# A change to a kernel

A Trainium2 kernel in Tile. Each change is traced through the code before it is run; then its result is given, and at the end why.

## The inputs

From the reference program:

~~~python
D_MODEL = 1024
BATCH = 1
SEQ = 512
DEPTH = 2
MEM_LEN = 256
N_MIXERS = 2
N_RET_LAYERS = (DEPTH + 1) // 2
N_CONV_LAYERS = DEPTH // 2
MIX_WIDTH = 2 * D_MODEL
XATTN_HEADS = 4
XATTN_WIDTH = MIX_WIDTH // 4
XATTN_HEAD_DIM = XATTN_WIDTH // XATTN_HEADS
BRANCH_WIDTH = MIX_WIDTH - XATTN_WIDTH
RET_HEADS = 8
RET_QK_DIM = D_MODEL // RET_HEADS
RET_V_DIM = BRANCH_WIDTH // RET_HEADS
CHUNK = 128
CONV_WIDTH = 31
ROPE_BASE = 10000.0
EPS = 1e-6
RET_IN_WIDTH = 2 * D_MODEL + BRANCH_WIDTH + XATTN_WIDTH + MIX_WIDTH
CONV_IN_WIDTH = 2 * BRANCH_WIDTH + XATTN_WIDTH + MIX_WIDTH
kernel_name = "hybrid_retention_conformer_memxattn"
_drawn_inputs = setup_inputs
def setup_inputs(seed: int = 0) -> dict:
    key = jax.random.key(seed)
    ks = jax.random.split(key, 20)
    f32 = jnp.float32
    nrm = lambda k, shape, scale: jax.random.normal(k, shape, f32) * scale
    x = jax.random.normal(ks[0], (BATCH, SEQ, D_MODEL), f32)
    mem = jax.random.normal(ks[1], (BATCH, MEM_LEN, D_MODEL), f32)
    offset = jax.random.randint(ks[2], (BATCH, 1), 0, 1024, dtype=jnp.int32)
    positions = offset + jnp.arange(SEQ, dtype=jnp.int32)[None, :]
    return {
        "x": x,
        "mem": mem,
        "positions": positions,
        "mem_norm_g": 1.0 + nrm(ks[3], (D_MODEL,), 0.02),
        "w_mem_kv": nrm(ks[4], (D_MODEL, 2 * XATTN_WIDTH), D_MODEL ** -0.5),
        "norm_pre_g": 1.0 + nrm(ks[5], (DEPTH, D_MODEL), 0.02),
        "norm_post_g": 1.0 + nrm(ks[6], (DEPTH, D_MODEL), 0.02),
        "ret_w_in": nrm(ks[7], (N_RET_LAYERS, D_MODEL, RET_IN_WIDTH), D_MODEL ** -0.5),
        "ret_w_out": nrm(ks[8], (N_RET_LAYERS, MIX_WIDTH, D_MODEL), MIX_WIDTH ** -0.5),
        "conv_w_in": nrm(ks[9], (N_CONV_LAYERS, D_MODEL, CONV_IN_WIDTH), D_MODEL ** -0.5),
        "conv_dw_w": nrm(ks[10], (N_CONV_LAYERS, CONV_WIDTH, BRANCH_WIDTH), CONV_WIDTH ** -0.5),
        "conv_dw_b": nrm(ks[11], (N_CONV_LAYERS, BRANCH_WIDTH), 0.02),
        "conv_ln_g": 1.0 + nrm(ks[12], (N_CONV_LAYERS, BRANCH_WIDTH), 0.02),
        "conv_ln_b": nrm(ks[13], (N_CONV_LAYERS, BRANCH_WIDTH), 0.02),
        "conv_w_out": nrm(ks[14], (N_CONV_LAYERS, MIX_WIDTH, D_MODEL), MIX_WIDTH ** -0.5),
    }
def setup_inputs(seed=0):
    import zlib
    import numpy as np
    out = dict(_drawn_inputs(seed))
    spreads = {}
    factors = {'mem_norm_g': 8.0,
     'norm_post_g': 2.702,
     'conv_ln_g': 27.524,
     'conv_ln_b': 27.15,
     'conv_dw_b': 3.322}
    for name, (base, spread) in spreads.items():
        noise = np.random.default_rng([zlib.crc32(name.encode()), seed]).standard_normal(out[name].shape)
        drawn = base * np.exp(spread * noise) if base else spread * noise
        out[name] = __import__('jax').numpy.asarray(drawn.astype(out[name].dtype))
    for name, factor in factors.items():
        out[name] = (out[name] * factor).astype(out[name].dtype)
    return out
~~~

## The kernel

This version passes the check below. Parts that the changes do not touch are left out, as marked.

~~~python
import math
from contextlib import ExitStack
import numpy as np
import concourse.bass as bass
import concourse.tile as tile
from concourse import mybir
from concourse._compat import with_exitstack
F32 = mybir.dt.float32
F32R = mybir.dt.float32r
I32 = mybir.dt.int32
AF = mybir.ActivationFunctionType
ALU = mybir.AluOpType
AX = mybir.AxisListType
PSUM = bass.MemoryType.PSUM
DRAM = bass.MemoryType.DRAM
P = 128
S = 512
NT = S // P
D = 1024
KD = D // P
M = 256
NH = 8
DK = 128
DV = 192
XH = 4
BW = 1536
NB = BW // P
CW = 31
EPS = 1e-6
SCALE = 1.0 / math.sqrt(128.0)
G = 512
GAMMA_LOG = np.log1p(-np.exp2(-5.0 - np.arange(NH, dtype=np.float64)))
CHUNK_DECAY = [float(np.exp(P * g)) for g in GAMMA_LOG]
WARM = 10
DBG = 1
RATE = (2.0, 2.0, 2.0, 2.0, 2.0, 2.0, 2.2, 2.2, 2.0, 2.0)
XA = {0: (0, 7, 13), 1: (4, 11, 19), 2: (9, 17, 25), 3: (15, 23, 30)}
LN = (28, 12, 14, 0, 3)
MAGIC = 12582912.0
TWO_PI = 2.0 * math.pi
def _bits(v, step):
    return round(v / step) * step
PI1 = _bits(TWO_PI, 2.0**-12)
PI2 = _bits(TWO_PI - PI1, 2.0**-24)
PI3 = TWO_PI - PI1 - PI2
def _turns(p):
    from fractions import Fraction
    one = 1 << 260
    def atan_inv(n):
        t = one // n
        s, k, sign = t, 3, -1
        while t:
            t //= n * n
            s += sign * (t // k)
            sign, k = -sign, k + 2
        return s
    pi = 4 * (4 * atan_inv(5) - atan_inv(239))
    f = Fraction((1 << p) * one, 2 * pi)
    f -= f.__floor__()
    if f > Fraction(1, 2):
        f -= 1
    c1 = round(f * 2**12) / 2.0**12
    r = f - Fraction(c1)
    c2 = round(r * 2**24) / 2.0**24
    c3 = float(r - Fraction(c2))
    q = 2.0**-p
    return c1 * q, c2 * q, c3 * q
TA = _turns(22)
TB = _turns(12)
@with_exitstack
def trunk(ctx, tc, x, mem, pos, g_cols, w_mem, post_g, w0, w1, dw_w, dw_b,
          ln_g, ln_b, c_mask, c_xi, c_zeta, c_inv, c_eye, out):
    nc = tc.nc
    ET = mybir.EngineType
    ctx.enter_context(tc.manual_schedule(
        engines={ET.PE, ET.Activation, ET.DVE, ET.Pool, ET.SP}))
    gp = ctx.enter_context(tc.tile_pool(name="gp", bufs=1))
    ps = ctx.enter_context(tc.tile_pool(name="ps", bufs=1, space=PSUM))
    dp = ctx.enter_context(tc.tile_pool(name="dp", bufs=1, space=DRAM))
    uid = [0]
    def nm(s):
        uid[0] += 1
        return f"{s}_{uid[0]}"
    def mm_ps():
        return ps.tile([P, 512], F32, tag="mm", bufs=4, name=nm("mm"))
    def tp_ps():
        return ps.tile([P, 512], F32, tag="tp", bufs=2, name=nm("tp"))
    def acc_ps():
        return ps.tile([P, 512], F32, tag="acc", bufs=2, name=nm("acc"))
    def big(dt, shape):
        return gp.tile(shape, dt, tag="big", bufs=8, name=nm("big"))
    def w4(shape=(P, D), dt=F32):
        return gp.tile(list(shape), dt, tag="w4", bufs=4, name=nm("w4"))
    def tiny(shape):
        return gp.tile(shape, F32, tag="tiny", bufs=32, name=nm("tiny"))
    ident = gp.tile([P, P], F32, name="ident")
    ones = gp.tile([P, P], F32, name="ones")
    nhalf = gp.tile([P, 8], F32, name="nhalf")
    gcols = gp.tile([P, 3, KD], F32, name="gcols")
    mkT = gp.tile([P, XH, M], F32, name="mkT")
    mv = gp.tile([P, 2, XH * P], F32, name="mv")
    taps = gp.tile([P, NB, CW], F32, name="taps")
    cvec = gp.tile([P, 3, NB], F32, name="cvec")
    zeta = gp.tile([P, NH], F32, name="zeta")
    inv = gp.tile([P, 1], F32, name="inv")
    x1d = dp.tile([S, D], F32, name="x1d")
# ... lines 107 to 115 left out
    units += [w1[i] for i in range(w1.shape[0])]
    nu = len(units)
    raws, his, los = {}, {}, {}
    sent = {"dma": 0, "conv": 0, "use": 0, "ahead": 0}
    held = []
    def send(upto):
        for i in range(sent["dma"], min(upto, sent["conv"] + 3, nu)):
            raws[i] = gp.tile([P, 2, G], F32, tag="wraw", bufs=3, name=nm("wraw"))
            nc.sync.dma_start(out=raws[i], in_=units[i].rearrange("p (k c) -> p k c", k=2))
            sent["dma"] = i + 1
    def conv_units(upto):
        for i in range(sent["conv"], min(upto, nu)):
            send(i + 1)
            hi = gp.tile([P, 2, G], F32R, tag="whi", bufs=5, name=nm("whi"))
            lo = gp.tile([P, 2, G], F32R, tag="wlo", bufs=5, name=nm("wlo"))
            raw = raws.pop(i)
            if i == 0:
                for k in range(2):
                    nc.scalar.copy(out=hi[:, k], in_=raw[:, k])
                    nc.vector.tensor_tensor(out=lo[:, k], in0=raw[:, k], in1=hi[:, k].bitcast(F32),
                                            op=ALU.subtract)
            else:
                nc.scalar.copy(out=hi, in_=raw)
            if i == 0:
                pass
            elif i < 12 or 56 <= i < 72 or i in (73, 75, 119, 121) or i > 122:
                nc.vector.tensor_tensor(out=lo, in0=raw, in1=hi.bitcast(F32), op=ALU.subtract)
            else:
                for k in range(2):
                    nc.gpsimd.tensor_tensor(out=lo[:, k], in0=raw[:, k],
                                            in1=hi[:, k].bitcast(F32), op=ALU.subtract)
            his[i], los[i] = hi, lo
            sent["conv"] = i + 1
    def prefetch():
        n = sent["use"]
        base = min(held) if held else n - 1
        conv_units(min(n + sent["ahead"], base + 5))
        send(sent["conv"] + 3)
    def next_unit(hold=False):
        i = sent["use"]
        sent["use"] += 1
        if hold:
            held.append(i)
        conv_units(i + 1)
        prefetch()
        return his.pop(i), los.pop(i)
    def release():
        held.pop(0)
        prefetch()
    filler, gls = [], {}
    def step():
        filler.pop(0)[1]()
    def weave(chunks, sides=(), fill=0.0):
        at = {}
        for pos_, fn in sides:
            at.setdefault(pos_, []).append(fn)
        due = 0.0
        for i, c in enumerate(chunks):
            c()
            due += fill
            for fn in at.pop(i, ()):
                fn()
                due += fill
            if DBG and i == len(chunks) - 1: print("filler", len(filler), due)
            while filler and due >= filler[0][0] and (filler[0][2] is None or filler[0][2] in gls):
                due -= filler[0][0]
                step()
            due = min(due, 2.0)
        assert not at, at
    def split3(dst, lhs, rhs, start, stop):
        (lh, ll), (rh, rl) = lhs, rhs
        nc.tensor.matmul(dst, lh, rh, start=start, stop=False)
        nc.tensor.matmul(dst, lh, rl, start=False, stop=False)
        nc.tensor.matmul(dst, ll, rh, start=False, stop=stop)
    def proj(hT, tok_major, evac, n=S):
        cnt = n // P if tok_major else 4
        acc, unit = [], []
        def chunk(u, a):
            if not acc:
                acc.extend(mm_ps() for _ in range(cnt))
            if a == 0:
                unit[:] = next_unit()
            hi, lo = unit
            for k in range(2):
                kt = 2 * u + k
                hs = hT(kt)
                if tok_major:
                    lhs = tuple(t[:, a * P:(a + 1) * P] for t in hs)
                    split3(acc[a], lhs, (hi[:, k, :], lo[:, k, :]), kt == 0, kt == 7)
                else:
                    lhs = tuple(w[:, k, a * P:(a + 1) * P] for w in (hi, lo))
                    split3(acc[a][:, :n], lhs, hs, kt == 0, kt == 7)
            if u == 3:
                evac(a, acc[a])
        return [lambda u=u, a=a: chunk(u, a) for u in range(4) for a in range(cnt)]
    def proj_halves(hT, evac, tok_major=False):
        acc, us = [], []
        def chunk_tok(a, kh):
            if not acc:
                acc.extend(mm_ps() for _ in range(4))
            for u in (2 * kh, 2 * kh + 1):
                if len(us) <= u:
                    us.append(next_unit(True))
                for kt in (2 * u, 2 * u + 1):
                    split3(acc[a], tuple(t[:, a * P:(a + 1) * P] for t in hT(kt)),
                           tuple(w[:, kt % 2, :] for w in us[u]), kt == 0, kt == 7)
                if a == 3:
                    release()
            if kh:
                evac(a, acc[a])
        if tok_major:
            return [lambda a=a, kh=kh: chunk_tok(a, kh) for a0 in (0, 2) for kh in range(2)
                    for a in (a0, a0 + 1)]
        def chunk(f, u, a):
            if not acc:
                acc.extend(mm_ps() for _ in range(4))
            if len(us) <= u:
                us.append(next_unit(True))
            fs = slice(f * 256, (f + 1) * 256)
            for kt in (2 * u, 2 * u + 1):
                w = tuple(w[:, kt % 2, a * P:(a + 1) * P] for w in us[u])
                split3(acc[a][:, fs], w, tuple(t[:, fs] for t in hT(kt)), kt == 0, kt == 7)
            if f == 1 and u == 3:
                evac(a, acc[a])
            if f == 1 and a == 3:
                release()
        return [lambda f=f, u=u, a=a: chunk(f, u, a)
                for f in range(2) for u in range(4) for a in range(4)]
    def rstd_two(ss):
        v, w, r = tiny([P, 1]), tiny([P, 1]), tiny([P, 1])
        nc.gpsimd.tensor_scalar(out=v, in0=ss[:, 0:1], scalar1=1.0 / D, scalar2=EPS,
                                op0=ALU.mult, op1=ALU.add)
        nc.gpsimd.tensor_scalar(out=w, in0=ss[:, 1:2], scalar1=1.0 / D, scalar2=v,
                                op0=ALU.mult, op1=ALU.add)
        nc.gpsimd.tensor_tensor(out=r, in0=w, in1=nhalf[:, 0:1], op=ALU.pow)
        return r
    def rstd_of(ss, n, width):
        v = tiny([P, width])
        nc.gpsimd.tensor_scalar(out=v, in0=ss, scalar1=1.0 / n, scalar2=EPS,
                                op0=ALU.mult, op1=ALU.add)
        r = tiny([P, width])
        nc.gpsimd.tensor_tensor(out=r, in0=v, in1=nhalf[:, :width], op=ALU.pow)
        return r
    def spread(col, dg, sp):
        for t in range(NT):
            nc.vector.tensor_scalar(out=dg[:, t * P:(t + 1) * P], in0=ident,
                                    scalar1=col[:, t:t + 1], scalar2=None, op0=ALU.mult)
        nc.tensor.matmul(sp, ones, dg, start=True, stop=True)
        return sp
    def bcast(row, n):
        return row.rearrange("(o n) -> o n", o=1).broadcast_to([P, n])
    def sum_squares(xt, junk):
        ss = tiny([P, 1])
        nc.scalar.activation(out=junk, in_=xt, func=AF.Square, accum_out=ss)
        return ss
    def transp(pt, xs, kp, ts_=(0, 1)):
        for t in ts_:
            for k in range(2):
                kt = 2 * kp + k
                nc.tensor.transpose(pt[:, (2 * k + t) * P:(2 * k + t + 1) * P],
                                    xs[t][:, kt * P:(kt + 1) * P], ident)
    def split_T(pt, kp, gcol, dst):
        for k in range(2):
            kt = 2 * kp + k
            hi, lo = dst(kt)
            src = pt[:, k * 256:(k + 1) * 256]
            nc.scalar.activation(out=hi, in_=src, func=AF.Copy, scale=gcol[:, kt:kt + 1])
        for k in range(2):
            kt = 2 * kp + k
            hi, lo = dst(kt)
            src = pt[:, k * 256:(k + 1) * 256]
            nc.vector.scalar_tensor_tensor(out=lo, in0=src, scalar=gcol[:, kt:kt + 1],
                                           in1=hi.bitcast(F32), op0=ALU.mult, op1=ALU.subtract)
    def transpose_split(xs, kp, gcol, dst):
        pt = tp_ps()
        transp(pt, xs, kp)
        split_T(pt, kp, gcol, dst)
    def normed(xt):
        xn = w4()
        r = rstd_of(sum_squares(xt, xn), D, 1)
        nc.vector.tensor_scalar(out=xn, in0=xt, scalar1=r, scalar2=None, op0=ALU.mult)
        return xn
    def make_hT():
        h = [[big(F32R, [P, 4, S]) for _ in range(2)] for _ in range(2)]
        def dst(half):
            return lambda kt: tuple(h[kt // 4][i][:, kt % 4, half * 256:(half + 1) * 256]
                                    for i in range(2))
        def get(kt):
            return tuple(h[kt // 4][i][:, kt % 4, :] for i in range(2))
        return dst, get
# ... lines 306 to 315 left out
    def x_load(half):
        xt = big(F32, [P, 2, D])
        nc.sync.dma_start(out=xt, in_=x[half * 256:(half + 1) * 256, :]
                          .rearrange("(t p) d -> p t d", p=P))
        xp.append(xt)
    warm = mm_ps()
    for i in range(WARM):
# ... lines 323 to 327 left out
    def mem_rstd():
        for t in range(2):
            mr[t] = rstd_of(sum_squares(mts[t], w4()), D, 1)
    kks = {}
    def evac_k(a, acc):
        kks[a] = w4([P, G])
        nc.scalar.activation(out=kks[a], in_=acc, func=AF.Copy, scale=mr[a])
    def mk_T(a):
        pt = tp_ps()
        for h in range(XH):
            nc.tensor.transpose(pt[:, h * P:(h + 1) * P], kks[a][:, h * P:(h + 1) * P], ident)
        nc.vector.tensor_copy(out=mkT[:, :, a * P:(a + 1) * P],
                              in_=pt.rearrange("p (h n) -> p h n", h=XH))
    def evac_v(a, acc):
        nc.scalar.activation(out=mv[:, a, :], in_=acc, func=AF.Copy, scale=mr[a])
# ... lines 343 to 351 left out
    def x_norm(half):
        xs[half] = [normed(xp[half][:, t, :]) for t in range(2)]
# ... lines 354 to 358 left out
    def xattn(xq, gx, yx):
        pes, pTs = {}, {}
        def scores(t):
            mx, nb = tiny([P, XH]), tiny([P, XH])
            scs = []
            for hp in range(2):
                sc = tp_ps()
                scs.append(sc)
                for j in range(2):
                    h = 2 * hp + j
# ... lines 369 to 371 left out
                nc.vector.reduce_max(out=mx[:, hs], in_=sc.rearrange("p (a b) -> p a b", a=2),
                                     axis=AX.X)
                nc.vector.tensor_scalar(out=nb[:, hs], in0=mx[:, hs], scalar1=-SCALE, scalar2=None,
                                        op0=ALU.mult)
            pes[t] = scs, nb
        def exps(t):
            scs, nb = pes[t]
            pe, sm = w4([P, XH, M]), tiny([P, XH])
            for h in range(XH):
                nc.scalar.activation(out=pe[:, h, :],
                                     in_=scs[h // 2][:, (h % 2) * M:(h % 2 + 1) * M],
                                     func=AF.Exp, bias=nb[:, h:h + 1], scale=SCALE,
                                     accum_out=sm[:, h:h + 1])
            pes[t] = pe, sm
        def probs(t):
            pe, sm = pes[t]
            ri = tiny([P, XH])
            nc.vector.reciprocal(out=ri, in_=sm)
            for h in range(XH):
                nc.scalar.activation(out=pe[:, h, :], in_=pe[:, h, :], func=AF.Copy,
                                     scale=ri[:, h:h + 1])
            pes[t] = pe
        def p_T(t):
            pe, pT = pes.pop(t), w4([P, 2, XH, P])
            pTs[t] = pT
            for m in range(2):
                pt = tp_ps()
                for h in range(XH):
                    nc.tensor.transpose(pt[:, h * P:(h + 1) * P], pe[:, h, m * P:(m + 1) * P], ident)
                nc.scalar.copy(out=pT[:, m], in_=pt.rearrange("p (h n) -> p h n", h=XH))
        def av(t):
            pT, po = pTs.pop(t), tp_ps()
            for h in range(XH):
                for m in range(2):
                    nc.tensor.matmul(po[:, h * P:(h + 1) * P], mv[:, m, h * P:(h + 1) * P],
                                     pT[:, m, h, :], start=m == 0, stop=m == 1)
            tok = slice(t * P, (t + 1) * P)
            g = gx[:, :, tok]
            nc.vector.tensor_tensor(out=g, in0=po.rearrange("p (h n) -> p h n", h=XH), in1=g,
                                    op=ALU.mult)
            nc.scalar.copy(out=yx[0][:, :, tok], in_=g)
        def yx_lo(t):
            tok = slice(t * P, (t + 1) * P)
            nc.vector.tensor_tensor(out=yx[1][:, :, tok], in0=gx[:, :, tok],
                                    in1=yx[0][:, :, tok].bitcast(F32), op=ALU.subtract)
        def sides(at):
            out = []
            for t, (s, p, a) in at.items():
                out += [(s, scores, t), (s + 1, exps, t), (s + 3, probs, t), (p, p_T, t),
                        (a, av, t), (a + 2, yx_lo, t)]
            return [(pos_, lambda fn=fn, t=t: fn(t)) for pos_, fn, t in out]
        return sides
    def part_of(sides, n):
        return [(pos_ - 16 * n, fn) for pos_, fn in sides if pos_ // 16 == n]
    def evac_copy(dst):
        return lambda a, acc: nc.scalar.copy(out=dst[:, a, :], in_=acc)
    def evac_silu(dst):
        return lambda a, acc: nc.scalar.activation(out=dst[:, a, :], in_=acc, func=AF.Silu)
    def out_proj(yT, layer, res, finish, junk, sides, mids=()):
        gpo = gp.tile([P, D], F32, tag="gb", bufs=1, name=nm("gpo"))
        nc.sync.dma_start(out=gpo, in_=bcast(post_g[layer], D))
        ss = [tiny([P, 2]) for _ in range(NT)]
        hold, acc, w = {}, [], []
        def mms(t, j, w):
            k = j % 2
            split3(acc[t], tuple(y[:, t * P:(t + 1) * P] for y in yT(j)),
                   (w[0][:, k, :], w[1][:, k, :]), j == 0, j == 15)
        def sumsq(t, half):
            nc.scalar.activation(out=junk(), in_=acc[t], func=AF.Square,
                                 accum_out=ss[t][:, half:half + 1])
        def lead(half, u, t):
            if u == 0 and t == 0:
                acc[:] = [mm_ps() for _ in range(NT)]
            if t == 0:
                w[:] = next_unit()
            for j in (2 * u, 2 * u + 1):
                mms(t, j, w)
            if u == 7:
                if "o0" not in hold:
                    wide = gp.tile([P, 3, NT, G], F32, tag="wide", bufs=1, name=nm("o0"))
                    hold["o0"] = wide[:, 0]
                    hold["xr"] = wide[:, 1:].rearrange("p a t c -> p (a t c)") \
                                            .rearrange("p (t d) -> p t d", t=NT)
                    nc.sync.dma_start(out=hold["xr"], in_=res.rearrange("(t p) d -> p t d", p=P))
                sumsq(t, 0)
                nc.vector.tensor_tensor(out=hold["o0"][:, t, :], in0=acc[t], in1=gpo[:, :G],
                                        op=ALU.mult)
        def last(t, part):
            if t == 0:
                hold[part] = next_unit(True)
            for j in range(8 + 2 * part, 10 + 2 * part):
                mms(t, j, hold[part])
            if t == NT - 1:
                held.pop(0)
            if part < 3:
                return
# ... lines 468 to 471 left out
        def post(t):
            y, r = hold["xr"][:, t, :], hold["r", t]
            for src, cs in ((hold["o0"][:, t, :], slice(0, G)), (hold["og", t], slice(G, D))):
                nc.vector.scalar_tensor_tensor(out=y[:, cs], in0=src, scalar=r,
                                               in1=y[:, cs], op0=ALU.mult, op1=ALU.add)
            finish(t, y)
        weave([lambda u=u, t=t: lead(0, u, t) for u in range(8) for t in range(NT)], sides)
        weave([lambda u=u, t=t: lead(1, u, t) for u in range(4) for t in range(NT)])
        weave([lambda t=t, p_=p_: last(t, p_) for t in range(NT) for p_ in range(4)],
              [(4 * t + 4, lambda t=t: post(t)) for t in range(NT - 1)] + list(mids))
        return lambda: post(NT - 1)
    def split_y(dst, j, src, lo_engine):
        yh, yl = dst[0][j], dst[1][j]
        nc.scalar.copy(out=yh, in_=src)
        lo_engine.tensor_tensor(out=yl, in0=src, in1=yh.bitcast(F32), op=ALU.subtract)
    def y_pair():
        return [[t[:, j, :] for j in range(4)] for t in (big(F32R, [P, 4, S]), big(F32R, [P, 4, S]))]
    with tc.tile_pool(name="l0", bufs=1) as lp:
        def w2(tag, bufs, shape=(P, S)):
            return lp.tile(list(shape), F32, tag=tag, bufs=bufs, name=nm(tag))
        cosT = lp.tile([P, S], F32, name="cosT")
        sinT = lp.tile([P, S], F32, name="sinT")
# ... lines 494 to 497 left out
        def rope_tables():
            pool = [w4([P, 4, 256]) for _ in range(2)]
            ang, tot, a, w, sn, cs, n = (pool[i // 4][:, i % 4, :] for i in range(7))
            def ts(o, i, a, b, op0, op1):
                nc.vector.tensor_scalar(out=o, in0=i, scalar1=a, scalar2=b, op0=op0, op1=op1)
            def stt(o, i, a, j, op1=ALU.add):
                nc.vector.scalar_tensor_tensor(out=o, in0=i, scalar=a, in1=j, op0=ALU.mult, op1=op1)
            def rnd(o, i, scale):
                ts(o, i, scale, MAGIC, ALU.mult, ALU.add)
                ts(o, o, MAGIC, 1.0, ALU.subtract, ALU.mult)
            nc.vector.tensor_copy(out=ang, in_=posi)
            nc.vector.tensor_scalar(out=ang, in0=ang, scalar1=inv, scalar2=None, op0=ALU.mult)
            for i, (pw, cs_) in enumerate(((22, TA), (12, TB))):
                rnd(a, ang, 2.0**-pw)
# ... lines 512 to 516 left out
                if i == 0:
                    stt(tot, a, cs_[2], w)
                else:
                    stt(w, a, cs_[2], w)
                    nc.vector.tensor_tensor(out=tot, in0=tot, in1=w, op=ALU.add)
# ... lines 522 to 530 left out
            pi = float(np.nextafter(np.float32(math.pi), np.float32(0)))
            ts(ang, ang, pi, -pi, ALU.min, ALU.max)
            nc.scalar.activation(out=sn, in_=ang, func=AF.Sin)
            nc.scalar.activation(out=cs, in_=ang, func=AF.Sin, scale=0.5)
            nc.vector.tensor_tensor(out=cs, in0=cs, in1=cs, op=ALU.mult)
            ts(cs, cs, -2.0, 1.0, ALU.mult, ALU.add)
            for hf in range(2):
# ... lines 538 to 542 left out
                ts(sinT[64:128, tok], sn[src], -1.0, 1.0, ALU.mult, ALU.mult)
        xq, gx = big(F32, [P, XH, S]), None
        yx = None
        vb = gp.tile([P, NT, BW], F32, tag="wide", bufs=1, name="vb")
        def evac_vb(c):
            return lambda t, acc: nc.scalar.copy(out=vb[:, t, c * G:(c + 1) * G], in_=acc)
# ... lines 549 to 555 left out
        yx = [big(F32R, [P, XH, S]) for _ in range(2)]
        xa = xattn(xq, gx, yx)({0: (1, 7, 11), 1: (9, 15, 19), 2: (17, 23, 27), 3: (25, 31, 34)})
        weave(proj(hT, True, evac_vb(1)), part_of(xa, 0))
        weave(proj(hT, True, evac_vb(2)), part_of(xa, 1))
        def rope(src, tag):
            a = w2("ra", 2)
            b = w2("rb", 2)
            nc.vector.tensor_tensor(out=a, in0=src, in1=cosT, op=ALU.mult)
            nc.vector.tensor_tensor(out=b[0:64], in0=src[64:128], in1=sinT[64:128], op=ALU.mult)
            nc.vector.tensor_tensor(out=b[64:128], in0=src[0:64], in1=sinT[0:64], op=ALU.mult)
            o = w2(tag, 2)
            nc.gpsimd.tensor_tensor(out=o, in0=a, in1=b, op=ALU.add)
            return o
        qk, mxs = {}, {}
        def evac_qk(g):
            def evac(a, acc):
                qk[2 * g + a // 2, a % 2] = rope(acc, "qk"[a % 2])
            return evac
        def load_mx(g):
            mx = mxs[g] = w2("mx", 2, [P, 2, 2, P])
            for i, c in enumerate((c_mask, c_xi)):
                nc.sync.dma_start(out=mx[:, i], in_=c[:, 2 * g * P:(2 * g + 2) * P]
                                  .rearrange("p (h n) -> p h n", h=2))
        def head(h, at):
# ... lines 580 to 595 left out
            def keys():
                k = qk[h, 1]
                kp = tp_ps()
                for c in range(NT - 1):
                    cc = slice(c * P, (c + 1) * P)
                    nc.tensor.transpose(kp[:, cc], k[:, cc], ident)
                kz = hold["kz"] = w2("kz", 1, [P, 3 * P])
                nc.scalar.activation(out=kz, in_=kp[:, :3 * P], func=AF.Copy,
                                     scale=zeta[:, h:h + 1])
            def state(cs):
                st = hold.setdefault("st", [])
                up = tp_ps()
                for c in cs:
# ... lines 609 to 611 left out
                for c in cs:
                    ud = up[:, (c % 2) * 256:(c % 2) * 256 + DV]
                    s_ = lp.tile([P, DV], F32, tag="st", bufs=4, name=nm("st"))
                    if c == 0:
                        nc.vector.tensor_copy(out=s_, in_=ud)
                    else:
                        nc.vector.scalar_tensor_tensor(out=s_, in0=st[-1], scalar=CHUNK_DECAY[h],
                                                       in1=ud, op0=ALU.mult, op1=ALU.add)
                    st.append(s_)
            def outs(cs):
                if cs[0] == 0:
# ... lines 623 to 625 left out
                for c in cs:
                    od = op[:, (c % 2) * 256:(c % 2) * 256 + DV]
                    nc.tensor.matmul(od, hold["sT"][:, c, :], vb[:, c, vs], start=True, stop=c == 0)
                    if c:
                        nc.tensor.matmul(od, hold["qx"][:, c - 1, :], hold["st"][c - 1],
                                         start=False, stop=True)
                    ops.append(od)
                for c in cs:
                    bs = tiny([P, 6])
# ... lines 635 to 643 left out
            def norm():
                mvs, ops, r = hold["mvs"], hold["ops"], hold["r"]
                for c in range(NT):
                    nc.vector.tensor_scalar(out=vb[:, c, vs], in0=ops[c], scalar1=mvs[:, c, 0:1],
                                            scalar2=r[:, c:c + 1], op0=ALU.subtract, op1=ALU.mult)
            parts = ((0, score), (1, keys), (3, lambda: state((0, 1))), (4, lambda: state((2,))),
                     (5, lambda: outs((0, 1))), (6, lambda: outs((2, 3))), (7, norm))
            return [(at + pos_, fn) for pos_, fn in parts]
        def head_sides(g):
            nxt_ = [(4, lambda: load_mx(g + 1))] if g < 3 else []
            return nxt_ + head(2 * g, 1) + head(2 * g + 1, 8)
        weave(proj(hT, False, evac_qk(0)), part_of(xa, 2) + [(8, lambda: load_mx(0))])
        for g in range(1, 4):
            weave(proj(hT, False, evac_qk(g)), head_sides(g - 1))
        def evac_gate(c):
            def evac(t, acc):
                sg = w2("ra", 2)
                nc.scalar.activation(out=sg, in_=acc, func=AF.Silu)
                vv = vb[:, t, c * G:(c + 1) * G]
                nc.vector.tensor_tensor(out=vv, in0=vv, in1=sg, op=ALU.mult)
            return evac
        ym = {}
        def y_T(ct):
            def go():
                c, j = ct // 4, ct % 4
                if j == 0:
                    ym[c] = y_pair()
                pt = tp_ps()
                for t in range(NT):
                    nc.tensor.transpose(pt[:, t * P:(t + 1) * P], vb[:, t, ct * P:(ct + 1) * P],
                                        ident)
                split_y(ym[c], j, pt, nc.vector)
            return go
# ... lines 677 to 679 left out
        def yT0(j):
            if j >= 4:
                return tuple(s[j % 4] for s in ym[j // 4 - 1])
            return tuple(s[:, j, :] for s in yx)
        nxt = {}
        def fin0(t, y):
            if t == 0:
                nxt["dst"], nxt["get"] = make_hT()
            nc.sync.dma_start(out=x1d[t * P:(t + 1) * P, :], in_=y)
            nxt["y", t] = y
        def sq(t):
            y = nxt["y", t]
            nxt[t] = w4()
            ss = tiny([P, 2])
            for i in range(2):
                cs = slice(i * G, (i + 1) * G)
                nc.scalar.activation(out=nxt[t][:, cs], in_=y[:, cs], func=AF.Square,
                                     accum_out=ss[:, i:i + 1])
            nxt["r", t] = rstd_two(ss)
        def scale(t):
            nc.vector.tensor_scalar(out=nxt[t], in0=nxt["y", t], scalar1=nxt["r", t],
                                    scalar2=None, op0=ALU.mult)
        def x1_T(kp):
            transpose_split([nxt[0], nxt[1]], kp, gcols[:, 2], nxt["dst"](0))
        post3 = out_proj(yT0, 0, x, fin0, lambda: w2("ra", 2),
                         [(2 * i, y_T(4 + i)) for i in range(8)],
                         [(13 + kp, lambda kp=kp: x1_T(kp)) for kp in range(3)]
                         + [(4 * t + i, lambda t=t, f=f: f(t))
                            for t in range(3) for i, f in ((5, sq), (6, scale))])
        hT = nxt["get"]
    with tc.tile_pool(name="l1", bufs=1) as lp:
        def w2(tag, bufs, shape=(P, S)):
            return lp.tile(list(shape), F32, tag=tag, bufs=bufs, name=nm(tag))
        PR = 5
        PAD = CW - 1
        NOFFS = [[0, 0], [5, 5], [6, 6], [7, 7], [9, 9], [10, 10]]
        cy = gp.tile([P, NB, S], F32, tag="wide", bufs=1, name="cy")
        def evac_ug(g):
            keep = {}
            def evac(a, acc):
                if a % 2 == 0:
                    keep["u"] = acc
                    return
                gl = lp.tile([P, PAD + S], F32, tag="gl", bufs=8, name=nm("gl"))
                nc.gpsimd.memset(gl[:, :PAD], 0.0)
                nc.scalar.activation(out=gl[:, PAD:], in_=acc, func=AF.Sigmoid)
                nc.vector.tensor_tensor(out=gl[:, PAD:], in0=keep["u"], in1=gl[:, PAD:],
                                        op=ALU.mult)
                gls[2 * g + a // 2] = gl
            return evac
        parts, accs = {}, {}
        def product(ct, k):
            gl, tap = gls[ct], taps[:, ct, k:k + 1]
            if k == 0:
                parts[ct] = w2("part", 2)
                nc.scalar.activation(out=parts[ct], in_=gl[:, k:k + S], func=AF.Identity,
                                     scale=tap, bias=cvec[:, 0, ct:ct + 1])
                return
            pr = w2("pr", PR)
            nc.scalar.activation(out=pr, in_=gl[:, k:k + S], func=AF.Copy, scale=tap)
            nc.gpsimd.tensor_tensor(out=parts[ct], in0=parts[ct], in1=pr, op=ALU.add)
        def tap_sum(ct, k, noff):
            if k == noff:
                accs[ct] = acc_ps()
            gl, ac, tap = gls[ct], accs[ct], taps[:, ct, k:k + 1]
            o = cy[:, ct, :] if k == CW - 1 else ac
            if k == 0:
                nc.vector.tensor_scalar(out=o, in0=gl[:, k:k + S], scalar1=tap,
                                        scalar2=cvec[:, 0, ct:ct + 1], op0=ALU.mult, op1=ALU.add)
                return
            nc.vector.scalar_tensor_tensor(
                out=o, in0=gl[:, k:k + S], scalar=tap,
                in1=parts[ct] if k == noff else ac, op0=ALU.mult, op1=ALU.add)
        def products(g):
            return [(0, lambda ct=2 * g + j, k=k: product(ct, k), 2 * g + j)
                    for k in range(max(NOFFS[g])) for j in range(2) if k < NOFFS[g][j]]
        def tap_sums(g):
            return [(1, lambda ct=2 * g + j, k=k: tap_sum(ct, k, NOFFS[g][j]), 2 * g + j)
                    for k in range(CW) for j in range(2) if k >= NOFFS[g][j]]
        def merge(a, b, stop=0.9):
            out, m = [], 0
            for i, f in enumerate(a):
                out.append(f)
                while m < len(b) and (i + 1) / len(a) >= stop * (m + 1) / len(b):
                    out.append(b[m])
                    m += 1
            return out + b[m:]
        late = {}
        def x1_T2():
            late["pt"] = [tp_ps(), tp_ps(), acc_ps(), acc_ps()]
            for kp in range(4):
                transp(late["pt"][kp], [nxt[2], None], kp, (0,))
        def x1_T3():
            for kp in range(4):
                transp(late["pt"][kp], [None, nxt[3]], kp, (1,))
                split_T(late["pt"][kp], kp, gcols[:, 2], nxt["dst"](1))
        NM = NB - 4
        ln = {}
        def gather(key, tile_):
            if key not in ln:
                ln[key] = tile_
                return
            if key + "s" not in ln:
                ln[key + "s"] = w2("sum", 1)
                nc.gpsimd.tensor_tensor(out=ln[key + "s"], in0=ln[key], in1=tile_, op=ALU.add)
                return
            nc.gpsimd.tensor_tensor(out=ln[key + "s"], in0=ln[key + "s"], in1=tile_, op=ALU.add)
        summed = []
        def done(g):
            summed.append(g)
            if g < 4:
                for ct in (2 * g, 2 * g + 1):
                    gather("ysum", cy[:, ct, :])
        def shift(ct):
            z = cy[:, ct, :]
            nc.vector.tensor_tensor(out=z, in0=z, in1=ln["m0s"], op=ALU.subtract)
        def square(ct):
            sq = w2("pr", PR)
            nc.scalar.activation(out=sq, in_=cy[:, ct, :], func=AF.Square)
            return sq
        def m0_mean():
            if DBG: print("m0", len(filler), len(summed))
            while len(summed) < NM // 2:
                step()
            m0 = tp_ps()
            nc.tensor.matmul(m0, ones, ln["ysums"], start=True, stop=True)
            ln["m0s"] = w2("m0", 1)
            nc.scalar.mul(out=ln["m0s"], in_=m0, mul=1.0 / (NM * P))
            ln["sq"] = []
            at = filler.index(mark) if mark in filler else 0
            rest, tail = filler[:at], [f for f in filler[at:] if f is not mark]
            more = [f for ct in range(NM) for f in moments(ct)]
            late = moments(NM) + moments(NM + 1) + [(0, late_mean, None)]
            n = len(more) * len(rest) // (len(rest) + len(tail))
            filler[:] = merge(rest, more[:n]) + merge(tail, more[n:] + late)
        mark = (0, lambda: None, None)
        def moments(ct):
            return [(1, lambda: shift(ct), None), (0, lambda: gather("dsum", square(ct)), None)]
        def late_mean():
            ln["d2"] = w2("part", 2)
            nc.gpsimd.tensor_tensor(out=ln["d2"], in0=cy[:, NM, :], in1=cy[:, NM + 1, :],
                                    op=ALU.add)
        def proj_conv(g):
            return proj(hT, False, evac_ug(g))
        R = RATE
        sent["ahead"] = 1
        weave(proj_halves(hT, evac_ug(0)),
              [(0, lambda: x1_T(3)), (2, post3), (4, x1_T2), (5, lambda: sq(3)), (7, lambda: scale(3)), (9, x1_T3)])
        sent["ahead"] = 3
        filler.extend(tap_sums(0)[:30])
        weave(proj_conv(1), fill=R[0])
        while filler:
            step()
        filler.extend(merge(tap_sums(0)[30:], products(1)))
        filler.append((0, lambda: done(0), None))
        weave(proj_conv(2), fill=R[1])
        for g in range(1, 3):
            filler.extend(merge(tap_sums(g), products(g + 1)))
            filler.append((0, lambda g=g: done(g), None))
        xq = big(F32, [P, XH, S])
        weave(proj(hT, False, evac_copy(xq)), fill=R[2])
        weave(proj_conv(3), fill=R[3])
        weave(proj_conv(4), fill=R[4])
        for g in range(3, 4):
            filler.extend(merge(tap_sums(g), products(g + 1)))
            filler.append((0, lambda g=g: done(g), None))
        gx = big(F32, [P, XH, S])
        weave(proj(hT, False, evac_silu(gx)), fill=R[5])
        yx = [big(F32R, [P, XH, S]) for _ in range(2)]
        xa = xattn(xq, gx, yx)(XA)
        weave(proj_conv(5), part_of(xa, 0), R[6])
        filler.extend(merge(tap_sums(4), products(5)))
        filler.append(mark)
        filler.extend(tap_sums(5))
        gates = [None] * 3
        def gate(c, sides, fill):
            if c < 2:
                g = big(F32, [P, 4, S])
                gates[c] = [g[:, j, :] for j in range(4)]
            else:
                gates[c] = [lp.tile([P, PAD + S], F32, tag="gl", bufs=8, name=nm("g2"))[:, :S]
                            for _ in range(4)]
            weave(proj(hT, False, lambda a, acc: nc.scalar.activation(
                out=gates[c][a], in_=acc, func=AF.Silu)), sides, fill)
        def ln_ready():
            if DBG: print("ready", len(filler))
            while filler:
                step()
            for ct in (NB - 2, NB - 1):
                shift(ct)
                ln["sq"].append(square(ct))
            nc.vector.tensor_tensor(out=ln["d2"], in0=cy[:, NB - 2, :], in1=ln["d2"], op=ALU.add)
            nc.vector.tensor_tensor(out=ln["d2"], in0=cy[:, NB - 1, :], in1=ln["d2"], op=ALU.add)
        def ln_sums():
            el, vr = tp_ps(), tp_ps()
            for i, sq in enumerate([ln["dsums"]] + ln["sq"]):
                nc.tensor.matmul(vr[0:1, :], ones[:, 0:1], sq, start=i == 0, stop=i == 2)
            nc.tensor.matmul(el, ones, ln["d2"], start=True, stop=True)
            es = ln["es"] = w2("m0", 1)
            nc.scalar.mul(out=es, in_=el, mul=1.0 / BW)
            e2 = w2("pr", PR)
            nc.vector.scalar_tensor_tensor(out=e2[0:1, :], in0=es[0:1, :], scalar=-float(BW),
                                           in1=es[0:1, :], op0=ALU.mult, op1=ALU.mult)
            vrow = ln["vrow"] = w2("pr", PR)
            nc.vector.tensor_tensor(out=vrow[0:1, :], in0=vr[0:1, :], in1=e2[0:1, :], op=ALU.add)
            for ct in range(3):
                centre(ct)
        def centre(ct):
            z = cy[:, ct, :]
            nc.vector.tensor_tensor(out=z, in0=z, in1=ln["es"], op=ALU.subtract)
        def ln_cols():
            vcol = tp_ps()
            for t in range(NT):
                nc.tensor.matmul(vcol[:, t:t + 1], ln["vrow"][0:1, t * P:(t + 1) * P],
                                 ones[0:1, 0:1], start=True, stop=True)
            vs_ = tiny([P, NT])
            nc.vector.tensor_copy(out=vs_, in_=vcol[:, :NT])
            ln["r"] = rstd_of(vs_, BW, NT)
        def ln_spread():
            ln["rb"] = spread(ln["r"], w2("pr", PR), acc_ps())
        ym = {}
        def z_norm(ct):
            z = cy[:, ct, :]
            if ct > 2:
                centre(ct)
            nc.vector.tensor_tensor(out=z, in0=z, in1=ln["rb"], op=ALU.mult)
            nc.scalar.activation(out=z, in_=z, func=AF.Silu, scale=cvec[:, 1, ct:ct + 1],
                                 bias=cvec[:, 2, ct:ct + 1])
        def z_gate(ct):
            c, j = ct // 4, ct % 4
            z = cy[:, ct, :]
            nc.vector.tensor_tensor(out=z, in0=z, in1=gates[c][j], op=ALU.mult)
            if ct in (0, 4):
                ym[c] = y_pair()
            if ct == 8:
                lo = big(F32R, [P, 4, S])
                ym[c] = [[], [lo[:, i, :] for i in range(4)]]
            if ct >= 8:
                ym[c][0].append(lp.tile([P, PAD + S], F32R, tag="gl", bufs=8,
                                        name=nm("yh"))[:, :S])
            split_y(ym[c], j, z, nc.gpsimd)
        def z_step(ct):
            if ct < NB:
                z_norm(ct)
            if ct:
                z_gate(ct - 1)
        mean_at = [[(LN[0] - 16 * c, m0_mean)] if LN[0] // 16 == c else [] for c in range(2)]
        gate(0, part_of(xa, 1) + mean_at[0], R[7])
        gate(1, part_of(xa, 2) + mean_at[1], R[8])
        gate(2, [(LN[1], ln_ready), (LN[2], ln_sums)], R[9])
        def fin1(t, y):
            nc.sync.dma_start(out=out[t * P:(t + 1) * P, :], in_=y)
        def yT1(j):
            if j >= 4:
                return tuple(s[j % 4] for s in ym[j // 4 - 1])
            return tuple(s[:, j, :] for s in yx)
        out_proj(yT1, 1, x1d, fin1, lambda: w2("pr", PR),
                 [(LN[3], ln_cols), (LN[4], ln_spread)]
                 + [(LN[4] + (i + 1) // 2, lambda i=i: z_step(i)) for i in range(NB + 1)])()
def _units(w, cols):
    k = w.shape[0]
    g = np.ascontiguousarray(w[:, cols]) if cols is not None else w
    n = g.shape[1] // G
    return g.reshape(k // 256, 2, P, n, G).transpose(3, 0, 2, 1, 4).reshape(n * (k // 256), P, 2 * G)
def _pairs(a, b, n):
    return [c for i in range(2 * n) for base in (a, b) for c in range(base + P * i, base + P * i + P)]
def kernel(**inputs):
    import concourse.bacc as bacc
    from concourse.bass_utils import run_bass_kernel_spmd
    a = {k: np.asarray(v) for k, v in inputs.items()}
    r_ = lambda s, e: list(range(s, e))
    cols0 = (r_(2048, 2560) + r_(3584, 4096) + r_(5632, 6144) + r_(2560, 3584) + _pairs(0, 1024, 4)
             + r_(4096, 5632))
    ug = _pairs(0, 1536, 6)
    cols1 = ug[:1536] + r_(3072, 3584) + ug[1536:2560] + r_(5120, 5632) + ug[2560:] + r_(3584, 5120)
    rows = r_(1536, 2048) + r_(0, 1536)
    w0 = np.concatenate([_units(a["ret_w_in"][0], cols0), _units(a["ret_w_out"][0][rows], None)])
    w1 = np.concatenate([_units(a["conv_w_in"][0], cols1), _units(a["conv_w_out"][0][rows], None)])
    idx = np.arange(P, dtype=np.float64)
    rel = idx[None, :] - idx[:, None]
    mask = np.where(rel[:, None, :] >= 0,
                    SCALE * np.exp(np.maximum(rel, 0)[:, None, :] * GAMMA_LOG[None, :, None]), 0.0)
    xi = np.broadcast_to(np.exp((idx[None, None, :] + 1) * GAMMA_LOG[None, :, None]), (P, NH, P))
    zeta = SCALE * np.exp((P - 1 - idx[:, None]) * GAMMA_LOG[None, :])
    inv = (10000.0 ** (-np.arange(64, dtype=np.float64) / 64)).astype(np.float32)
    chan = lambda v: np.ascontiguousarray(v.reshape(NB, P).T)
    host = {
# ... lines 967 to 969 left out
        "g_cols": np.concatenate([v.reshape(KD, P).T for v in (a["mem_norm_g"], *a["norm_pre_g"])], 1),
        "w_mem": _units(a["w_mem_kv"], None),
        "post_g": a["norm_post_g"],
        "w0": w0,
# ... lines 974 to 980 left out
        "c_zeta": zeta.astype(np.float32),
        "c_inv": np.concatenate([inv, inv])[:, None],
        "c_eye": np.eye(P, dtype=np.float32),
    }
    host = {k: np.ascontiguousarray(v) for k, v in host.items()}
    nc = bacc.Bacc("TRN2", target_bir_lowering=False, num_devices=1)
    aps = [nc.dram_tensor(f"in_{k}", v.shape, mybir.dt.from_np(v.dtype), kind="ExternalInput").ap()
           for k, v in host.items()]
    o = nc.dram_tensor("out_0", (S, D), F32, kind="ExternalOutput").ap()
# ... lines 990 to 994 left out
~~~

## The check

Each version is built for the chip and then run in the instruction-level simulator with its race detector on. The run must end, and the outputs must be finite and agree with the reference within bounds. A version can fail by a data race, a semaphore race, a deadlock, NaN or inf, wrong values, a read of memory that it has not written, or a refusal by the build. The simulator fills memory that was never written with NaN and refuses most reads of bytes that still belong to an earlier tile. Tile gives a tile its slot at its first write; tiles of one tag take their slots in the order in which the code first writes them, while other ready work may be reordered; a deadlock over slots is found when the kernel is built. The race detector takes semaphore waits and drains, with what follows from them, as order. Queue order serves between TensorE's matmuls and transposes, except in the row-tile case below; on another engine it does not order a compute instruction's write after an earlier compute instruction's read, whatever the distance. It also counts as data races, when nothing orders them, two engines on one PSUM bank and 32-partition quadrant, reads included; two matmuls from different row tiles of one tiling mode into one bank and quadrant; and two Pool instructions in which different Q7 cores both read or both write the same 16 partitions, the cores being counted from each operand's start partition. A wait on an engine's compute instruction covers its earlier compute instructions. Most reads of SBUF or PSUM bytes last written under another tensor's name are refused, padding included.

## Change 1, to the kernel above

~~~diff
--- before.py
+++ after.py
@@ -33,9 +33,10 @@
 CHUNK_DECAY = [float(np.exp(P * g)) for g in GAMMA_LOG]
 WARM = 10
 DBG = 1
-RATE = (2.0, 2.0, 2.0, 2.0, 2.0, 2.0, 2.2, 2.2, 2.0, 2.0)
+RATE = (1.9, 1.9, 1.9, 1.9, 1.9, 1.9, 1.7, 1.7, 1.9, 1.9)
 XA = {0: (0, 7, 13), 1: (4, 11, 19), 2: (9, 17, 25), 3: (15, 23, 30)}
-LN = (28, 12, 14, 0, 3)
+OFFLOAD = 1.0
+LN = (4, 12, 14, 0, 3)
 MAGIC = 12582912.0
 TWO_PI = 2.0 * math.pi
 def _bits(v, step):
@@ -162,25 +163,31 @@
     def release():
         held.pop(0)
         prefetch()
-    filler, gls = [], {}
+    filler, offload, gls, accs, hooks = [], [], {}, {}, []
     def step():
         filler.pop(0)[1]()
     def weave(chunks, sides=(), fill=0.0):
         at = {}
-        for pos_, fn in sides:
-            at.setdefault(pos_, []).append(fn)
-        due = 0.0
+        for pos_, fn, *cost in sides:
+            at.setdefault(pos_, []).append((fn, *cost, 0.0))
+        due = more = 0.0
         for i, c in enumerate(chunks):
             c()
             due += fill
-            for fn in at.pop(i, ()):
+            for fn, cost, *_ in at.pop(i, ()):
                 fn()
-                due += fill
+                due += fill * cost
+            for hook in hooks:
+                hook()
             if DBG and i == len(chunks) - 1: print("filler", len(filler), due)
             while filler and due >= filler[0][0] and (filler[0][2] is None or filler[0][2] in gls):
                 due -= filler[0][0]
                 step()
             due = min(due, 2.0)
+            more = min(more + OFFLOAD, 2.0) if fill else 0.0
+            while offload and more >= 1 and offload[0][2] in gls and offload[0][2] - 2 in accs:
+                more -= 1
+                offload.pop(0)[1]()
         assert not at, at
     def split3(dst, lhs, rhs, start, stop):
         (lh, ll), (rh, rl) = lhs, rhs
@@ -417,12 +424,12 @@
         def sides(at):
             out = []
             for t, (s, p, a) in at.items():
-                out += [(s, scores, t), (s + 1, exps, t), (s + 3, probs, t), (p, p_T, t),
-                        (a, av, t), (a + 2, yx_lo, t)]
-            return [(pos_, lambda fn=fn, t=t: fn(t)) for pos_, fn, t in out]
+                out += [(s, scores, t, 1.0), (s + 1, exps, t, 0.0), (s + 3, probs, t, 0.0),
+                        (p, p_T, t, 0.7), (a, av, t, 1.3), (a + 2, yx_lo, t, 0.0)]
+            return [(pos_, lambda fn=fn, t=t: fn(t), cost) for pos_, fn, t, cost in out]
         return sides
     def part_of(sides, n):
-        return [(pos_ - 16 * n, fn) for pos_, fn in sides if pos_ // 16 == n]
+        return [(pos_ - 16 * n, fn, cost) for pos_, fn, cost in sides if pos_ // 16 == n]
     def evac_copy(dst):
         return lambda a, acc: nc.scalar.copy(out=dst[:, a, :], in_=acc)
     def evac_silu(dst):
@@ -727,7 +734,7 @@
                                         op=ALU.mult)
                 gls[2 * g + a // 2] = gl
             return evac
-        parts, accs = {}, {}
+        parts = {}
         def product(ct, k):
             gl, tap = gls[ct], taps[:, ct, k:k + 1]
             if k == 0:
@@ -740,6 +747,8 @@
             nc.gpsimd.tensor_tensor(out=parts[ct], in0=parts[ct], in1=pr, op=ALU.add)
         def tap_sum(ct, k, noff):
             if k == noff:
+                while any(f[2] == ct for f in offload):
+                    offload.pop(0)[1]()
                 accs[ct] = acc_ps()
             gl, ac, tap = gls[ct], accs[ct], taps[:, ct, k:k + 1]
             o = cy[:, ct, :] if k == CW - 1 else ac
@@ -784,9 +793,15 @@
                 nc.gpsimd.tensor_tensor(out=ln[key + "s"], in0=ln[key], in1=tile_, op=ALU.add)
                 return
             nc.gpsimd.tensor_tensor(out=ln[key + "s"], in0=ln[key + "s"], in1=tile_, op=ALU.add)
-        summed = []
+        summed = {}
+        def mean_hook():
+            if 3 in summed:
+                summed[3] += 1
+                if summed[3] == LN[0]:
+                    m0_mean()
+        hooks.append(mean_hook)
         def done(g):
-            summed.append(g)
+            summed[g] = 0
             if g < 4:
                 for ct in (2 * g, 2 * g + 1):
                     gather("ysum", cy[:, ct, :])
@@ -799,8 +814,6 @@
             return sq
         def m0_mean():
             if DBG: print("m0", len(filler), len(summed))
-            while len(summed) < NM // 2:
-                step()
             m0 = tp_ps()
             nc.tensor.matmul(m0, ones, ln["ysums"], start=True, stop=True)
             ln["m0s"] = w2("m0", 1)
@@ -826,31 +839,24 @@
         weave(proj_halves(hT, evac_ug(0)),
               [(0, lambda: x1_T(3)), (2, post3), (4, x1_T2), (5, lambda: sq(3)), (7, lambda: scale(3)), (9, x1_T3)])
         sent["ahead"] = 3
-        filler.extend(tap_sums(0)[:30])
+        for g in range(6):
+            offload.extend(products(g))
+            filler.extend(tap_sums(g))
+            if g < 4:
+                filler.append((0, lambda g=g: done(g), None))
+            if g == 4:
+                filler.append(mark)
         weave(proj_conv(1), fill=R[0])
-        while filler:
-            step()
-        filler.extend(merge(tap_sums(0)[30:], products(1)))
-        filler.append((0, lambda: done(0), None))
         weave(proj_conv(2), fill=R[1])
-        for g in range(1, 3):
-            filler.extend(merge(tap_sums(g), products(g + 1)))
-            filler.append((0, lambda g=g: done(g), None))
         xq = big(F32, [P, XH, S])
         weave(proj(hT, False, evac_copy(xq)), fill=R[2])
         weave(proj_conv(3), fill=R[3])
         weave(proj_conv(4), fill=R[4])
-        for g in range(3, 4):
-            filler.extend(merge(tap_sums(g), products(g + 1)))
-            filler.append((0, lambda g=g: done(g), None))
         gx = big(F32, [P, XH, S])
         weave(proj(hT, False, evac_silu(gx)), fill=R[5])
         yx = [big(F32R, [P, XH, S]) for _ in range(2)]
         xa = xattn(xq, gx, yx)(XA)
         weave(proj_conv(5), part_of(xa, 0), R[6])
-        filler.extend(merge(tap_sums(4), products(5)))
-        filler.append(mark)
-        filler.extend(tap_sums(5))
         gates = [None] * 3
         def gate(c, sides, fill):
             if c < 2:
@@ -923,9 +929,8 @@
                 z_norm(ct)
             if ct:
                 z_gate(ct - 1)
-        mean_at = [[(LN[0] - 16 * c, m0_mean)] if LN[0] // 16 == c else [] for c in range(2)]
-        gate(0, part_of(xa, 1) + mean_at[0], R[7])
-        gate(1, part_of(xa, 2) + mean_at[1], R[8])
+        gate(0, part_of(xa, 1), R[7])
+        gate(1, part_of(xa, 2), R[8])
         gate(2, [(LN[1], ln_ready), (LN[2], ln_sums)], R[9])
         def fin1(t, y):
             nc.sync.dma_start(out=out[t * P:(t + 1) * P, :], in_=y)
~~~

### Trace

1. Hunks, in order.
- RATE drops to 1.9 or 1.7. OFFLOAD is new. LN[0] goes from 28 to 4.
- `offload`, `accs`, `hooks` become trunk-level. `weave` gains a side cost, a hook call and an `offload` loop that emits `product` (tags "part", "pr").
- `sides` and `part_of` carry 3-tuples.
- `tap_sum` flushes `offload` before `acc_ps()` (tag "acc").
- `summed` becomes a dict and `mean_hook` calls `m0_mean` (tags "tp", "m0"). The flush loop in `m0_mean` goes.
- All `tap_sums` and `products` are queued at once, with `done(0..3)` and `mark`. `mean_at` goes.

2. Do the tuples unpack? `(fn, *cost, 0.0)` gives `(fn, 0.0)` for a 2-tuple side and `(fn, cost, 0.0)` for a 3-tuple; `for fn, cost, *_` takes both. Every printed `part_of` call receives `xa`. Lines 549 to 555 and 677 to 679 are left out. In layer 0 `offload` and `hooks` are empty. No shape or engine changes, so there is no new operand.

3. Queue sizes, from NOFFS and CW = 31. Tap sums per group: 62, 52, 50, 48, 44, 42. Products: 0, 10, 12, 14, 18, 20. Each weave with a `fill` has 16 chunks; in that of `proj_conv(g)`, `gls[2g]` appears at chunk 13 and `gls[2g+1]` at chunk 15. At 1.9, 16 × 1.9 = 30.4 gives 30 steps per weave.

4. Weaves by hand.
- `proj_conv(1)`: 30 of group 0. `product(2,0)` at chunk 13; `(3,0)` and `(2,1)` at 15.
- `proj_conv(2)`: 60 of 62. The other 7 group-1 products run at chunks 0 to 6. `product(4,0)` is held, since 2 is not in `accs`.
- xq weave: chunk 1 ends group 0, runs `done(0)` and `tap_sum(2,5)`. 28 of group 1; all 12 group-2 products.
- `proj_conv(3)`: 24 end group 1; group 2 starts at chunk 13 (26.6), 6 steps. 3 group-3 products.
- `proj_conv(4)`: 36 of 50; 11 products end group 3.
- gx weave: 14 end group 2, then 16 of group 3, starting at chunk 7 (15.2). 10 of 18 group-4 products.
- `proj_conv(5)` at 1.7: side costs total 6.7. The cumulative budget is 29.58 at chunk 12, 33.49 at 13 and 38.59 at 15. The last 8 group-4 products run at chunks 0 to 7. The 32 remaining steps of group 3, `done(3)` and `tap_sum(8,9)` are reached at chunk 13. 6 of group 4; 3 group-5 products.
Every product of a group precedes its first tap sum, so the flush pops nothing and cannot look up a missing `gls` key.

5. Tag "part", bufs 2. Can `parts[ct] = w2("part", 2)` be written while two others are live? The last reader of `parts[ct-2]` is `tap_sum(ct-2, noff)`, which sets `accs[ct-2]` and emits the read in one call. The guard `offload[0][2] - 2 in accs` therefore places the write of `parts[4]` after the read of `parts[2]`, and that of `parts[11]` after the read of `parts[9]`. For ct 2 and 3 the tag is empty. The slot wait points back in code order.

6. When does `m0_mean` run? Hooks precede the filler loop, so `summed[3]` is 1 at chunk 14, 2 at chunk 15, 3 at chunk 0 of `gate(0)` and 4 at chunk 1. All four `done` calls have fed `ln["ysums"]` by then, which replaces the removed loop. The counter equals 4 once; later weaves, `out_proj` included, only raise it. `ln["sq"]` and `ln["m0s"]` exist long before `ln_ready`.

7. Tag "tp", bufs 2, at the new place of `m0 = tp_ps()`. `scores(3)` takes both slots at position 15 and holds them until `exps(3)` at position 16, chunk 0 of `gate(0)`. A hook firing between the two would wait on a later ScalarE read. It fires at position 17, after `p_T(2)`, whose two tiles are read by `nc.scalar.copy` inside the same call. `m0` is read at once by `nc.scalar.mul`. The Trainium skill, in "PSUM — Partial Sum Buffer", warns that two engines on one bank and quadrant collide; here the matmul, then the ScalarE read, form a tracked dependency on one tile.

8. The merge. Chunk 0 of `gate(0)` took one step, so `rest` = 37, `tail` = 42, n = 16 × 37 // 79 = 7. `shift(0..7)` follow `done(3)`, so `cy[:, 0..7]` is written and gathered. `shift(8)` is item 10 of 14 in the tail, after 27 tail steps; `cy[:, 8]` and `cy[:, 9]` were finished in `rest`. `late_mean` comes after 38 tail steps, behind both shifts. Its `w2("part", 2)` follows `tap_sum(10,10)` and `tap_sum(11,10)`, the first two tail entries, so both slots are released. Tag "sum", bufs 1: `dsums` is first written after the `m0` matmul read `ysums`.

9. Tag "pr", bufs 5. `gather("dsum", square(0))` keeps that tile until the second gather. The merge puts square 0 after 10 `rest` steps and one shift, cumulative step 12, chunk 5 (11.9 at chunk 4, 13.6 at 5). Square 1 is at cumulative step 23, chunk 9 (19.89, then 23.8). Chunks 5 to 8 emit four products, each taking a "pr" tile. Square 1 is thus the fifth tile after square 0. In a strict ring it would need the slot of its own co-operand. Is the allocation a ring? Tile takes slots from the tag's free pool. Tag "big", bufs 8, shows this in unchanged lines: after four `hT` tiles, `xq`, `gx` and two `yx`, the tile of `gate(0)` is the ninth, and `hT` is still read by `gate(1)` and `gate(2)`, so it takes the freed `xq` slot. Here each product tile is released by its Pool add, emitted straight after it. At most square 0 stays pinned, which leaves four slots for square 1.

10. Remaining tags. "acc": a group's two accumulators are taken only after the previous group's `k = 30` steps, by filler order. "gl", bufs 8: `gls[8]`, `gls[9]` need two frees and group 0 is done; `gls[10]`, `gls[11]` come after groups 1 and 2. The last group-5 product runs at chunk 0 of `gate(1)`; the tail begins near chunk 4 there. `while filler: step()` in `ln_ready` drains the few steps left before `shift(10)`. The removed blocks held no explicit waits. The taps summed per channel and the statistics are unchanged.

11. Weighing. No certain fault was found. The riskiest new access is the write of square 1 into tag "pr" while square 0 is pinned; it is closed by the Pool add after each `pr = w2("pr", PR)` with free-slot allocation. Next is the early `parts[ct]` write, closed by `offload[0][2] - 2 in accs`. A deadlock over slots is the residual risk. The version is expected to pass.

Verdict before the run: it passes the check (chance of passing: 82 in 100).

### Result

The version passed the check.

## Why change 1 passed

A near version deadlocked:

~~~text
DeadlockException: Deadlock detected!
Tile wraw_764_4268 (needed by I-4269, InstDMACopy from kernel.py::125) is waiting for a slot of tag 'wraw' of pool 'gp' (bufs=3); all of that tag's slots are held by wraw_739_4117, wraw_744_4162, wraw_749_4207.
Tile mm_760_4261 (needed by I-4288, InstMatmult from kernel.py::194) is waiting for a slot of tag 'mm' of pool 'ps' (bufs=4); all of that tag's slots are held by mm_730_4065, mm_731_4066, mm_758_4259, mm_759_4260.
Tile part_753_4242 (needed by I-4243, InstActivation from kernel.py::742) is waiting for a slot of tag 'part' of pool 'l1' (bufs=2); all of that tag's slots are held by part_724_4036, part_726_4058.
[cut]
~~~

From that version to this one:

~~~diff
--- before.py
+++ after.py
@@ -34,7 +34,7 @@
 WARM = 10
 DBG = 1
-RATE = (2.0, 2.0, 2.0, 2.0, 2.0, 2.0, 2.2, 2.2, 2.0, 2.0)
+RATE = (1.9, 1.9, 1.9, 1.9, 1.9, 1.9, 1.7, 1.7, 1.9, 1.9)
 XA = {0: (0, 7, 13), 1: (4, 11, 19), 2: (9, 17, 25), 3: (15, 23, 30)}
-OFFLOAD = 0.55
+OFFLOAD = 1.0
 LN = (4, 12, 14, 0, 3)
 MAGIC = 12582912.0
@@ -164,5 +164,5 @@
         held.pop(0)
         prefetch()
-    filler, offload, gls, hooks = [], [], {}, []
+    filler, offload, gls, accs, hooks = [], [], {}, {}, []
     def step():
         filler.pop(0)[1]()
@@ -186,5 +186,5 @@
             due = min(due, 2.0)
             more = min(more + OFFLOAD, 2.0) if fill else 0.0
-            while offload and more >= 1 and offload[0][2] in gls:
+            while offload and more >= 1 and offload[0][2] in gls and offload[0][2] - 2 in accs:
                 more -= 1
                 offload.pop(0)[1]()
@@ -735,5 +735,5 @@
                 gls[2 * g + a // 2] = gl
             return evac
-        parts, accs = {}, {}
+        parts = {}
         def product(ct, k):
             gl, tap = gls[ct], taps[:, ct, k:k + 1]
~~~

The tightest place is the new `offload` queue. `product(ct, 0)` writes `parts[ct] = w2("part", 2)`, a tag with two slots. A part is released only after `tap_sum(ct, noff)` reads it through `in1=parts[ct] if k == noff else ac`. With the products no longer merged into `filler`, a third part can be written before that read is emitted. The guard `offload[0][2] - 2 in accs` prevents this: `tap_sum` sets `accs[ct]` in the same call that emits the read, so `parts[4]` follows the read of `parts[2]`. The rule comes from the code and the message: a first write needs a free slot, and the reader that frees it must not be queued behind that write or behind anything that depends on it.

The near version's loop tested only `offload[0][2] in gls`. Its message shows `part_753_4242`, needed by an `InstActivation`, waiting on tag 'part' (bufs=2), held by `part_724_4036` and `part_726_4058`. By count these are `parts[4]` waiting on `parts[2]` and `parts[3]`: at RATE 2.0 and OFFLOAD 0.55, `product(4,0)` is emitted at chunk 14 of `proj_conv(2)` and `tap_sum(2,5)` only at chunk 15. The changed RATE and OFFLOAD do not mend this: at 1.9 and 1.0 the product would come at chunk 13 without the guard. The stalled ScalarE queue likely also holds back PSUM evacuation and weight conversion, hence the 'mm' and 'wraw' waits; the message is cut. In the original kernel, `merge(tap_sums(g), products(g + 1))` put both releasing tap sums ahead of the next group's products. This deadlock is found at build time, so no program reaches a chip.

The trace in hindsight. The forecast was right. Step 5 decided it: the guard `offload[0][2] - 2 in accs` is the line the near version lacked, and its message names tag 'part'. By recount the tail begins at chunk 3 of `gate(1)`, which step 10 gives as near chunk 4; the last group-5 product, at chunk 0, still precedes it. Step 11 ranked the "pr" write above the "part" write; the near version's deadlock shows "part" as the live risk. The pass settles the slot doubts of steps 7, 9 and 10 for this build: no deadlock on "tp", "pr", "acc" or "gl". Step 2 could not check the `weave` calls in the left-out lines; the pass settles them.

To carry over. When producers that write a small-bufs tag are moved to their own emission queue, check that each new tile's first write is emitted only after the reader that frees a slot. Here that meant tying `parts[ct]` to `accs[ct - 2]`.
